# A change to a kernel

A Trainium2 kernel in Tile for eight cores. Each change is traced through the code before it is run; then its result is given, and at the end why.

## The inputs

From the reference program:

~~~python
D_MODEL = 1024
BATCH = 1
SEQ = 1024
DEPTH = 1
N_ATTN_HEADS = 8
HEAD_DIM = 64
ATTN_WIDTH = N_ATTN_HEADS * HEAD_DIM
N_CONV_GROUPS = 8
CONV_GROUP_DIM = 64
CONV_WIDTH = N_CONV_GROUPS * CONV_GROUP_DIM
CONV_KSIZE = 3
D_FF = 2816
Q_BLOCK = 128
N_SUBLAYERS = 3
N_MOD = 3
EPS = 1e-6
FFN_RES_WEIGHT = 0.5
MIX_IN_WIDTH = 3 * CONV_WIDTH + 3 * ATTN_WIDTH + 2 * D_MODEL
kernel_name = "hybrid_shortconv_stickbreaking_macaron_block"
_drawn_inputs = setup_float32
def setup_float32(seed: int = 0) -> dict:
    key = jax.random.key(0)
    ks = jax.random.split(key, 24)
    f32 = jnp.float32
    L, D = DEPTH, D_MODEL
    def nrm(k, shape, s):
        return jax.random.normal(k, shape, f32) * s
    return {
        "x": nrm(ks[0], (BATCH, SEQ, D), 1.0),
        "c": nrm(ks[1], (BATCH, D), 1.0),
        "w_ada": nrm(ks[2], (L, D, N_SUBLAYERS * N_MOD * D), 0.5 * D ** -0.5),
        "b_ada": nrm(ks[3], (L, N_SUBLAYERS * N_MOD * D), 0.02),
        "norm1_g": 1.0 + nrm(ks[4], (L, D), 0.02),
        "ffn1_w_gu": nrm(ks[5], (L, D, 2 * D_FF), D ** -0.5),
        "ffn1_w_down": nrm(ks[6], (L, D_FF, D), D_FF ** -0.5),
        "norm2_g": 1.0 + nrm(ks[7], (L, D), 0.02),
        "w_mix_in": nrm(ks[8], (L, D, MIX_IN_WIDTH), D ** -0.5),
        "b_merge": nrm(ks[9], (L, 2, D), 0.02),
        "conv_w": nrm(ks[10], (L, CONV_KSIZE, CONV_WIDTH), CONV_KSIZE ** -0.5),
        "w_conv_out": nrm(ks[11], (L, CONV_WIDTH, D), CONV_WIDTH ** -0.5),
        "w_attn_out": nrm(ks[12], (L, ATTN_WIDTH, D), ATTN_WIDTH ** -0.5),
        "w_out": nrm(ks[13], (L, D, D), D ** -0.5),
        "norm3_g": 1.0 + nrm(ks[14], (L, D), 0.02),
        "ffn2_w_gu": nrm(ks[15], (L, D, 2 * D_FF), D ** -0.5),
        "ffn2_w_down": nrm(ks[16], (L, D_FF, D), D_FF ** -0.5),
        "final_g": 1.0 + nrm(ks[17], (D,), 0.02),
    }
def setup_float32(seed=0):
    import zlib
    import numpy as np
    out = dict(_drawn_inputs(seed))
    spreads = {}
    factors = {'norm1_g': 8.0,
     'norm2_g': 7.217,
     'b_merge': 8.0,
     'norm3_g': 64.0,
     'final_g': 8.093,
     'w_attn_out': 3.04}
    for name, (base, spread) in spreads.items():
        noise = np.random.default_rng([zlib.crc32(name.encode()), seed]).standard_normal(out[name].shape)
        drawn = base * np.exp(spread * noise) if base else spread * noise
        out[name] = __import__('jax').numpy.asarray(drawn.astype(out[name].dtype))
    for name, factor in factors.items():
        out[name] = (out[name] * factor).astype(out[name].dtype)
    return out
def setup_inputs():
    return {k: jnp.asarray(v).astype(jnp.bfloat16) for k, v in setup_float32(0).items()}
~~~

## The kernel

This version passes the check below. Parts that the changes do not touch are left out, as marked.

~~~python
import contextlib
import itertools
import concourse.bass as bass
import concourse.tile as tile
from concourse import mybir
BF = mybir.dt.bfloat16
F32 = mybir.dt.float32
ALU = mybir.AluOpType
AF = mybir.ActivationFunctionType
AX = mybir.AxisListType
GROUPS = [list(range(8))]
ALL = ("core_a", "core_b", "hbm")
P = 128
H = 64
EPS = 1e-6
HS = 2816 // 8
HT = ((0, 128), (128, 128), (256, 96))
NEG = -1.0e30
def input_shard_spec():
    return {
        "x": (None, ALL, None),
        "c": (None, ALL),
        "w_ada": (None, ALL, None),
        "ffn1_w_down": (None, ALL, None),
        "ffn2_w_down": (None, ALL, None),
    }
def kernel(tc, ins, outs):
    nc = tc.nc
    pid = nc.sync.partition_id()
    pidv = nc.vector.partition_id()
    pidg = nc.gpsimd.partition_id()
    paced = []
    def load(out, in_, depth=0, eng=None, after=None):
        i = (eng or nc.sync).dma_start(out=out, in_=in_)
        prev = [after] if after is not None else []
        if depth:
            if len(paced) >= depth:
                prev.append(paced[-depth])
            paced.append(i)
        for p in prev:
            tc.add_manual_dep(i.ins, p.ins.name,
                              mybir.DependencyInfo(mybir.DependencyClass.Sync, mybir.DependencyReason.DATA),
                              reason="pace weight loads")
        return i
    with (
        tc.sbuf_pool(name="wp", bufs=1) as wp,
        tc.sbuf_pool(name="ap", bufs=1) as ap,
# ... lines 48 to 52 left out
    ):
# ... lines 54 to 56 left out
        def exchange(name, dst, sems, hold=None):
            if hold is not None:
                tc.hold_ready_signals(GROUPS, sent_by[hold].ins, stream=name)
            with tc.collective(replica_groups=GROUPS, shared_outs=[d[:] for d in dst], sems=sems, stream=name) as cc:
                with tc.issue_after(sent_by[order[-1]].ins) if order else contextlib.nullcontext():
                    yield cc
            sent_by[name] = cc.last_trigger
            order.append(name)
        def b1(name, shape=None, dt=F32):
            return pb.tile(shape or [P, 512], dt, name=name, tag="b1")
        def b2(name):
            return pa.tile([P, 1024], F32, name=name, tag="b2")
        xr = ap.tile([P, 1024], BF, name="xr", tag="t0")
        for c in range(2):
            load(xr[:, c * 512:(c + 1) * 512], ins["x"][0, :, c * 512:(c + 1) * 512])
        craw = ap.tile([P, 1], BF, name="craw")
        load(craw[:], ins["c"][0, :].rearrange("(p o) -> p o", o=1), eng=nc.scalar)
        wada = wp.tile([P, 9216], BF, name="wada", tag="Wg")
        load(wada[:, 0:2048], ins["w_ada"][0, :, 0:2048])
        vec = ap.tile([P, P], BF, name="vec")
        load(vec[0:72, :], ins["b_ada"][0, :].rearrange("(j p) -> j p", p=P))
        for i, nm in enumerate(("norm1_g", "norm2_g", "norm3_g")):
            load(vec[72 + 8 * i:80 + 8 * i, :], ins[nm][0, :].rearrange("(j p) -> j p", p=P))
        load(vec[96:112, :], ins["b_merge"][0, :, :].rearrange("t (j p) -> (t j) p", p=P), eng=nc.gpsimd)
        load(vec[112:124, :], ins["conv_w"][0, :, :].rearrange("t (j p) -> (t j) p", p=P), eng=nc.gpsimd)
        fgr = ap.tile([8, P], BF, name="fgr")
        load(fgr[:], ins["final_g"][:].rearrange("(j p) -> j p", p=P), eng=nc.gpsimd)
        def load_gu(nm, tag, depth=0):
            w = wp.tile([P, 8, 2, HS], BF, name=nm + "_s", tag=tag)
            src = ins[nm][0, :, :].rearrange("(k p) (g n) -> p k g n", p=P, g=2)
            for k in range(8):
                load(w[:, k, :, :], src[:, k, :, bass.ds(pid * HS, HS)], depth)
            return w
        def load_dn(nm, tag, depth=0, after=None):
            w = wp.tile([P, 3, 1024], BF, name=nm + "_s", tag=tag)
            src = ins[nm][0, :, :]
            for t in range(2):
                load(w[:, t, :], src[t * P:(t + 1) * P, :], depth, after=after if t == 0 else None)
            load(w[0:96, 2, :], src[256:352, :], depth)
            return w
        D = 3
        wgu1 = load_gu("ffn1_w_gu", "wgu1")
        wd1 = load_dn("ffn1_w_down", "wd1", D)
        for i in range(2048, 9216, 1024):
            load(wada[:, i:i + 1024], ins["w_ada"][0, :, i:i + 1024], D)
        ident = ap.tile([P, P], BF, name="ident")
        nc.gpsimd.memset(ident[:], 0.0)
        nc.gpsimd.affine_select(out=ident[:], in_=ident[:], pattern=[[-1, P]], compare_op=ALU.not_equal,
                                fill=1.0, base=0, channel_multiplier=1)
        nhalf = ap.tile([P, 1], F32, name="nhalf")
        nc.vector.memset(nhalf[:], -0.5)
        epst = ap.tile([P, 1], F32, name="epst")
        nc.vector.memset(epst[:], EPS)
        ones = ap.tile([P, P], BF, name="ones")
        nc.vector.memset(ones[:], 1.0)
        neg1 = ap.tile([P, P], BF, name="neg1")
        nc.vector.memset(neg1[:], -1.0)
        zer = ap.tile([P, P], BF, name="zer")
        nc.vector.memset(zer[:], 0.0)
        hsel = ap.tile([P, 2], F32, name="hsel")
        nc.vector.memset(hsel[:], 0.0)
        nc.vector.memset(hsel[0:64, 0:1], 1.0)
        nc.vector.memset(hsel[64:128, 1:2], 1.0)
        hmask = ap.tile([P, 1], F32, name="hmask")
        nc.vector.tensor_copy(hmask[:], hsel[:, bass.ds(pidv % 2, 1)])
        halo = ap.tile([P, 9, 8], F32, name="halo")
        nc.vector.memset(halo[:, 0, :], 0.0)
        tri = ap.tile([P, P], BF, name="tri")
        nc.gpsimd.affine_select(out=tri[:], in_=neg1[:], pattern=[[-1, P]], compare_op=ALU.is_gt,
                                fill=0.0, base=0, channel_multiplier=1)
        maskn = ap.tile([P, P], BF, name="maskn")
        nc.gpsimd.affine_select(out=maskn[:], in_=zer[:], pattern=[[1, P]], compare_op=ALU.is_gt,
                                fill=NEG, base=0, channel_multiplier=-1)
        scr = ap.tile([P, 1], F32, name="scr")
        def warm(n, bank=b1):
            ps = bank("warm")
            for i in range(n):
                nc.tensor.matmul(ps[:, 0:512].rearrange("p (a b) -> p a b", a=4), lhsT=zer[:],
                                 rhs=zer[:].unsqueeze(1).broadcast_to([P, 4, P]), start=True, stop=True)
        vecT = ap.tile([P, 124], F32, name="vecT")
        mod = ap.tile([P, 72], F32, name="mod")
        def ada_mm(lo, hi, tag):
            ps = b1("psada" + tag)
            for j in range(lo, hi):
                nc.tensor.matmul(ps[:, 2 * (j - lo):2 * (j - lo) + 2], lhsT=wada[:, j * P:(j + 1) * P], rhs=chl[:],
                                 start=True, stop=True)
            return lo, hi, tag, ps
        def ada_send(lo, hi, tag, ps, hold=None):
            n = hi - lo
            mine = ap.tile([P, n], F32, name="mine" + tag)
            mr = nc.vector.tensor_reduce(mine[:], ps[:, 0:2 * n].rearrange("p (n t) -> p n t", t=2), AX.X, ALU.add)
            every = ap.tile([P, 8, n], F32, name="every" + tag)
            with exchange("ada" + tag, [every], 1, hold) as cc:
                recv = cc.sems[0]
                inc = cc.remote_dma_broadcast_einops(every[:], mine[:], remote_sem=recv, repeat="R p f -> S p R f")
                cc.wait_inc(recv, inc, acquire=[every[:]])
            return lo, hi, every, mr
        def ada_sum(lo, hi, every, sent):
            red = ap.tile([P, hi - lo], F32, name="red%d" % lo)
            nc.vector.tensor_reduce(red[:], every[:].rearrange("p r f -> p f r"), AX.X, ALU.add)
            nc.vector.tensor_tensor(mod[:, lo:hi], red[:], vecT[:, lo:hi], ALU.add)
        def gscale(i):
            gs = ap.tile([P, 8], F32, name="gs%d" % i)
            nc.vector.scalar_tensor_tensor(gs[:], in0=mod[:, 24 * i + 8:24 * i + 16], scalar=1.0,
                                           in1=vecT[:, 72 + 8 * i:80 + 8 * i], op0=ALU.add, op1=ALU.mult)
            return gs
        def gate_half(i):
            gh = ap.tile([P, 8], F32, name="gh%d" % i)
            nc.vector.tensor_scalar(gh[:], mod[:, 24 * i + 16:24 * i + 24], 0.5, None, ALU.mult)
            return gh
        nc.scalar.activation(scr[:], epst[:], AF.Silu)
        junk = sp.tile([P, 1024], BF, name="junk", tag="w2", bufs=2)
        ssq = ap.tile([P, 5], F32, name="ssq")
        nc.vector.memset(ssq[:, 4:5], 1024 * EPS)
        cact = ap.tile([P, 1], F32, name="cact")
        for c in range(2):
            a, b, e = 512 * c, 512 * c + 256, 512 * c + 512
            nc.vector.tensor_tensor_reduce(junk[:, a:b], xr[:, a:b], xr[:, a:b], 1.0, 0.0, ALU.mult, ALU.add, ssq[:, 2 * c:2 * c + 1])
            nc.scalar.activation(junk[:, b:e], xr[:, b:e], AF.Square, accum_out=ssq[:, 2 * c + 1:2 * c + 2])
            if c == 0:
                nc.scalar.activation(cact[:], craw[:], AF.Silu)
        inv1 = ap.tile([P, 2], F32, name="inv1")
        nc.vector.tensor_reduce(inv1[:, 0:1], ssq[:], AX.X, ALU.add)
        nc.gpsimd.tensor_tensor(inv1[:, 1:2], inv1[:, 0:1], nhalf[:], ALU.pow)
        warm(8)
        chl = ap.tile([P, 2], BF, name="chl")
        nc.vector.tensor_copy(chl[:, 0:1], cact[:])
        nc.vector.tensor_tensor(chl[:, 1:2], cact[:], chl[:, 0:1], ALU.subtract)
        ada_a = ada_mm(0, 16, "a")
        xn = ap.tile([P, 1024], BF, name="xn", tag="t1")
        nc.vector.tensor_scalar(xn[:], xr[:], inv1[:, 1:2], 32.0, ALU.mult, ALU.mult)
        ada_a = ada_send(*ada_a)
        xnT = ap.tile([P, 8, P], BF, name="xnT", tag="t2")
        xnf = xnT[:].rearrange("p a b -> p (a b)")
        for c in range(2):
            pst = b1("pst", [P, 512], BF)
            for d in range(4):
                nc.tensor.transpose(pst[:, d * P:(d + 1) * P], xn[:, (4 * c + d) * P:(4 * c + d + 1) * P], ident[:])
            (nc.vector.tensor_copy, nc.scalar.copy)[c](xnf[:, c * 512:(c + 1) * 512], pst[:])
        psv = b1("psv", [P, P], BF)
        nc.tensor.transpose(psv[:, 0:124], vec[0:124, :], ident[0:124, 0:124])
        nc.vector.tensor_copy(vecT[:], psv[:, 0:124])
        xT = ap.tile([P, 8, P], BF, name="xT")
        pst2 = b1("pst2", [P, 1024], BF)
        for d in range(8):
            nc.tensor.transpose(pst2[:, d * P:(d + 1) * P], xr[:, d * P:(d + 1) * P], ident[:])
        nc.scalar.copy(xT[:].rearrange("p a b -> p (a b)"), pst2[:])
        psf = b1("psf", [P, 8], BF)
        nc.tensor.transpose(psf[:], fgr[:], ident[0:8, 0:8])
        ada_sum(*ada_a)
        gs1 = gscale(0)
        fgT = ap.tile([P, 8], F32, name="fgT")
        nc.vector.tensor_copy(fgT[:], psf[:])
        warm(4)
        def gather(src, dst, n, chunks, name, hold=None):
            m = 8 // chunks
            with exchange(name, [dst[:, n, :, :, :]], chunks, hold) as cc:
                incs = []
                for i in range(chunks):
                    s = slice(i * m, (i + 1) * m)
                    incs.append(cc.remote_dma_broadcast_einops(
                        dst[:, n, s, :, :], src[:, s, n * H:(n + 1) * H], remote_sem=cc.sems[i],
                        repeat="R p k f -> S p k R f"))
                for i in range(chunks):
                    cc.wait_inc(cc.sems[i], incs[i], acquire=[dst[:, n, i * m:(i + 1) * m, :, :]])
        xna = ap.tile([P, 2, 8, 8, H], BF, name="xna", tag="A2")
        gather(xnT, xna, 0, 4, "xg0")
        scp = ap.tile([P, 1], F32, name="scp")
        with tc.issue_after(sent_by["xg0"].ins):
            nc.gpsimd.tensor_copy(scp[:], hsel[:, bass.ds(pidg % 2, 1)])
        def mod1(n, k):
            v = xna[:, n, k, :, :].rearrange("p r f -> p (r f)")
            nc.vector.tensor_scalar(v, v, gs1[:, k:k + 1], mod[:, k:k + 1], ALU.mult, ALU.add)
        def table(func, after):
            nc.scalar.activation(scr[0:after.shape[0], :], after, func, scale=0.0, bias=epst[0:after.shape[0], :])
        def rows(n):
            return slice(n * H, (n + 1) * H)
        def cols(v, m, f):
            return v.unsqueeze(2).broadcast_to([P, m, f])
        def gate_up(u, wgu, hT, n, t, hooks={}, split=1, bias=None):
            h0, hn = HT[t]
            pg, pu = b1("pg"), b1("pu")
            for g, ps in ((0, pg), (1, pu)):
                for k in range(8):
                    nc.tensor.matmul(ps[0:hn, :], lhsT=wgu[:, k, g, h0:h0 + hn],
                                     rhs=u[:, n, k, :, :].rearrange("p r f -> p (r f)"), start=k == 0, stop=k == 7)
                    if (g, k) in hooks:
                        hooks[g, k]()
            silu_mul(hT, n, t, pg, pu, bias, split)
        def silu_mul(hT, n, t, pg, pu, bias=None, split=1, inv=None, between=None):
            hn = HT[t][1]
            sg = sp.tile([P, 1024], F32, name="sg", tag="spf", bufs=2)
# ... lines 249 to 253 left out
            for q in range(split):
                def part(v):
                    return v.rearrange("p (r f) -> p r f", f=H)[:, :, q * f:(q + 1) * f]
# ... lines 257 to 260 left out
                else:
# ... lines 262 to 264 left out
                    nc.vector.scalar_tensor_tensor(o, in0=u, scalar=bias[0:hn, 2 * t + 1:2 * t + 2], in1=s,
                                                   op0=ALU.add, op1=ALU.mult)
        def gate_up_first(u, wgu, hT, ready):
            ps = [[b1("pg"), b1("pu")] for t in range(2)]
            for k in range(8):
                ready(k)
                for t in range(2):
                    for g in range(2):
                        nc.tensor.matmul(ps[t][g][:], lhsT=wgu[:, k, g, t * P:(t + 1) * P],
                                         rhs=u[:, 0, k, :, :].rearrange("p r f -> p (r f)"), start=k == 0, stop=k == 7)
            for t in range(2):
                silu_mul(hT, 0, t, *ps[t])
        def gate_up_scaled(u, wgu, hT, t, bias, inv, hook=None, between=None):
            ps = [b1("pg"), b1("pu")]
            for k in range(8):
                for g in range(2):
                    nc.tensor.matmul(ps[g][:], lhsT=wgu[:, k, g, t * P:(t + 1) * P],
                                     rhs=u[:, 0, k, :, :].rearrange("p r f -> p (r f)"), start=k == 0, stop=k == 7)
                if hook is not None:
                    hook(k)
            silu_mul(hT, 0, t, *ps, bias=bias, inv=inv, between=between)
        def gate_up_rows(u, wgu, hT, n, between=None, scale=None):
            hr = sp.tile([P, 4, 96], BF, name="hr", tag="part", bufs=8)
            sg = sp.tile([P, 4, 96], F32, name="sg", tag="spf", bufs=2)
            for i in (0, 2):
                ps = pa.tile([P, 2, 256], F32, name="pgr", tag="b2")
                for b in range(2):
                    for k in range(8):
                        nc.tensor.matmul(ps[:, b, 0:192].rearrange("p (g n) -> p g n", g=2),
                                         lhsT=u[:, n, k, 2 * (i + b):2 * (i + b) + 2, :].rearrange("p r f -> p (r f)"),
                                         rhs=wgu[:, k, :, 256:352], start=k == 0, stop=k == 7)
                if scale is not None:
                    if i == 0:
                        w = sp.tile([P, 4, 192], F32, name="gw", tag="spf", bufs=2)
                    for b in range(2):
                        nc.vector.scalar_tensor_tensor(w[:, i + b, :], in0=ps[:, b, 0:192], scalar=scale[0][:, i + b:i + b + 1],
                                                       in1=scale[1][:], op0=ALU.mult, op1=ALU.add)
                    ps = w[:, i:i + 2, :]
                nc.scalar.activation(sg[:, i:i + 2, :], ps[:, :, 0:96], AF.Silu)
                if scale is None:
                    nc.vector.tensor_tensor(hr[:, i:i + 2, :], ps[:, :, 96:192], sg[:, i:i + 2, :], ALU.mult)
                if between is not None and i == 0:
                    between()
            if scale is not None:
                for i in (0, 2):
                    nc.vector.tensor_tensor(hr[:, i:i + 2, :], w[:, i:i + 2, 96:192], sg[:, i:i + 2, :], ALU.mult)
            def turn():
                pt = pa.tile([P, 512], BF, name="ptr", tag="b2")
                for b in range(4):
                    nc.tensor.transpose(pt[0:96, b * P:(b + 1) * P], hr[:, b, :], ident[:])
                nc.vector.tensor_copy(hT[0:96, 2, n, :], pt[0:96, :])
            return turn
        def down(hT, wd, rv, n, name, hold, hooks={}, f=H):
            copies = []
            with exchange(name, [rv], 48 if name == "d10" else 8, hold) as cc:
                incs = []
                pds = {}
                def mm(d, ts):
                    if d not in pds:
                        pds[d] = b1("pd", [P, 8, f])
                    for t in ts:
                        hn = HT[t][1]
                        nc.tensor.matmul(pds[d][:], lhsT=wd[0:hn, t, d * P:(d + 1) * P], rhs=hT[0:hn, t, n, :].rearrange("p (r f) -> p r f", f=H)[:, :, 0:f],
                                         start=t == 0, stop=t == 2)
# ... lines 329 to 332 left out
                for d in range(8):
                    mm(d, (2,) if d < 4 else (0, 1, 2))
                    pd = pds[d]
                    part = sp.tile([P, 8, f], BF, name="part", tag="part", bufs=8)
# ... lines 337 to 344 left out
        def residual(rs, rv, h, hprev, gh, sq, ds):
            f = rs.stop - rs.start
            def add(d, ysum):
                nc.vector.scalar_tensor_tensor(h[:, d, rs], in0=ysum[:], scalar=gh[:, d:d + 1],
                                               in1=hprev[:, d, rs], op0=ALU.mult, op1=ALU.add)
                if d % 2 and sq is not None:
                    nc.scalar.activation(sq[:, d - 1:d + 1, 0:f], h[:, d - 1:d + 1, rs], AF.Square)
            last = None
            for d in ds:
                ysum = sp.tile([P, f], F32, name="ysum", tag="ysum", bufs=3)
# ... lines 355 to 359 left out
        def residual_pe(n, recv, h, hprev, gh, sq, d0):
            ys = b1("ys", [P, 2, H])
            for d in range(2):
                for i in range(8):
                    nc.tensor.matmul(ys[:, d, :], lhsT=ident[:], rhs=recv[:, n, d0 + d, i, :], start=i == 0, stop=i == 7)
            def rest():
                for d in range(2):
                    nc.vector.scalar_tensor_tensor(h[:, d0 + d, rows(n)], in0=ys[:, d, :], scalar=gh[:, d0 + d:d0 + d + 1],
                                                   in1=hprev[:, d0 + d, rows(n)], op0=ALU.mult, op1=ALU.add)
                nc.scalar.activation(sq[:, d0:d0 + 2, :], h[:, d0:d0 + 2, rows(n)], AF.Square)
            return rest
        def new_sq():
            return sp.tile([P, 8, H], BF, name="sq", tag="sq", bufs=2)
        def scaled(h, gs, rs):
            f = rs.stop - rs.start
            t = sp.tile([P, 8, f], F32, name="hn", tag="w2", bufs=2)
            nc.vector.tensor_tensor(t[:], h[:, :, rs], cols(gs[:], 8, f), ALU.mult)
            return t
        def inverse_rms(sq, inv, rs, after=None):
            f = rs.stop - rs.start
            pss = b2("pss")
            for d in range(8):
                nc.tensor.matmul(pss[:, 0:f], lhsT=ones[:], rhs=sq[:, d, :], start=d == 0, stop=d == 7)
            rt = sp.tile([P, H], F32, name="rt", tag="rt", bufs=2)
            nc.scalar.activation(rt[:, 0:f], pss[:, 0:f], AF.Sqrt, scale=1.0 / 1024, bias=epst[:])
            if after is not None:
                table(after, rt[:, 0:1])
            nc.vector.reciprocal(inv[:, rs], rt[:, 0:f])
        def modulated(n, t, inv, i, u, m=4, eng=None):
            eng = eng or nc.vector
            ws = []
            for c in range(0, 8, m):
                w = u[:, c:c + m, rows(n)]
                if i is not None:
                    w = sp.tile([P, m, H], F32, name="mw", tag="ccs", bufs=2)[:]
                eng.tensor_tensor(w, t[:, c:c + m, :], inv[:, rows(n)].unsqueeze(1).broadcast_to([P, m, H]), ALU.mult)
                ws.append(w)
            for c in range(0, 8, m):
                if i is not None:
                    eng.tensor_tensor(u[:, c:c + m, rows(n)], ws[c // m],
                                            cols(mod[:, 24 * i + c:24 * i + c + m], m, H), ALU.add)
        h1 = ap.tile([P, 8, P], F32, name="h1", tag="hA")
        u2 = ap.tile([P, 8, P], BF, name="u2", tag="umod")
        inv2 = ap.tile([P, P], F32, name="inv2")
        hT1 = ap.tile([P, 3, 2, 512], BF, name="hT1", tag="hT")
        recv1 = ap.tile([P, 2, 8, 8, H], BF, name="recv1", tag="A4")
        gate_up_first(xna, wgu1, hT1, lambda k: mod1(0, k))
        turn = gate_up_rows(xna, wgu1, hT1, 0)
        hold = nc.gpsimd.tensor_copy(scp[0:96, :], wd1[0:96, 2, 1023:1024])
        with tc.issue_after(hold.ins):
            gather(xnT, xna, 1, 4, "xg1", "xg0")
        down(hT1, wd1, recv1[:, 0, :, :, :], 0, "d10", "xg0", {"pre": turn})
        for k in range(8):
            mod1(1, k)
        ada_b = ada_send(*ada_mm(16, 72, "b"), hold="xg0")
        sent = ada_b[3]
        ada_sum(*ada_b)
        gh1, gh2, gh3 = gate_half(0), gate_half(1), gate_half(2)
        gs2, gs3 = gscale(1), gscale(2)
        shl = ap.tile([P, 8, 2], BF, name="shl")
        nc.vector.tensor_copy(shl[:, :, 0], mod[:, 48:56])
        nc.vector.tensor_tensor(shl[:, :, 1], mod[:, 48:56], shl[:, :, 0], ALU.subtract)
        sq = new_sq()
        def residual_first(lo, hi):
            return lambda: residual(rows(0), recv1[:, 0, :, :, :], h1, xT, gh1, None, range(lo, hi))
        def square_first(lo, hi):
            for d in range(lo, hi, 2):
                nc.scalar.activation(sq[:, d:d + 2, :], h1[:, d:d + 2, rows(0)], AF.Square)
        def last_first():
            residual_first(7, 8)()
            nc.vector.tensor_tensor(hs[:], h1[:, :, rows(0)], cols(gs2[:], 8, H), ALU.mult)
        hs = sp.tile([P, 8, H], F32, name="hn", tag="w2", bufs=2)
        gate_up(xna, wgu1, hT1, 1, 0, hooks={(1, 7): residual_first(0, 4)})
        gate_up(xna, wgu1, hT1, 1, 1, hooks={(1, 7): residual_first(4, 6)})
        square_first(0, 6)
        residual_first(6, 7)()
        turn = gate_up_rows(xna, wgu1, hT1, 1, last_first)
        square_first(6, 8)
        table(AF.Sqrt, hT1[0:96, 1, 1, 0:1])
        def norm2_first():
            turn()
            inverse_rms(sq, inv2, rows(0))
            modulated(0, hs, inv2, 1, u2)
        copies = down(hT1, wd1, recv1[:, 1, :, :, :], 1, "d11", "adab", {"pre": norm2_first})
        wmi = ins["w_mix_in"][0, :, :].rearrange("(k p) n -> p k n", p=P)
        wcv = wp.tile([P, 8, 1536], BF, name="wcv", tag="Wconv")
        for k in range(8):
            load(wcv[:, k, :], wmi[:, k, 0:1536], 2 if k < 3 else D, after=sent if k == 1 else None)
        wqk = wp.tile([P, 8, 1024], BF, name="wqk", tag="Wqkv_a")
        for k in range(8):
            load(wqk[:, k, :], wmi[:, k, 1536:2560], D)
        wv = wp.tile([P, 8, 512], BF, name="wv", tag="Wqkv_b")
        for k in range(0, 8, 2):
            load(wv[:, k:k + 2, :], wmi[:, k:k + 2, 2560:3072], 2 if k < 4 else D, after=copies[7] if k == 2 else None)
        wgt = wp.tile([P, 8, 2048], BF, name="wgt", tag="Wg")
# ... lines 455 to 458 left out
        def column(ps, w, c0, c, n):
            for k in range(8):
                nc.tensor.matmul(ps[:, c, :], lhsT=w[:, k, c0 + c * P:c0 + (c + 1) * P],
                                 rhs=u2[:, k, rows(n)], start=k == 0, stop=k == 7)
        vc = ap.tile([P, 4, P + 2], F32, name="vc")
        cbs = ap.tile([P, 4, P], F32, name="cbs")
        def conv_steps(n):
# ... lines 466 to 468 left out
            ccs = sp.tile([P, 4, H], F32, name="ccs", tag="ccs", bufs=2)
            nc.scalar.copy(ccs[:], pcc[:, 0:4, :])
            yield lambda: nc.vector.tensor_tensor(vc[:, :, 2 + n * H:2 + (n + 1) * H], pcc[:, 4:8, :], ccs[:], ALU.mult)
            pcb = b1("pcb", [P, 4, H])
            for c in range(4):
# ... lines 474 to 477 left out
        th = ap.tile([P, 16, P], F32, name="th")
        def gate_steps(g):
            for n in range(2):
                pgt = b1("pgt", [P, 8, H])
                for c in range(8):
                    column(pgt, wgt, g * 1024, c, n)
                    if c == 7:
                        yield lambda n=n, pgt=pgt: nc.vector.tensor_tensor(
                            th[:, 8 * g:8 * g + 8, rows(n)], pgt[:], cols(vecT[:, 96 + 8 * g:104 + 8 * g], 8, H), ALU.add)
                    else:
                        yield
        def gate_tanh(gs, rs):
            t = th[:, gs, rs]
            nc.scalar.activation(t, t, AF.Tanh, scale=0.5)
        qks = ap.tile([P, 2, 4, 2, P], BF, name="qks", tag="hB")
        def qk_in(n):
            ps = [b1("pqk", [P, 4, H]) for g in range(2)]
            for g in (1, 0):
                for c in range(4):
                    column(ps[g], wqk, 512 * g, c, n)
                    yield
            nc.scalar.copy(qks[:, 1, :, :, rows(n)], ps[1][:].unsqueeze(2).broadcast_to([P, 4, 2, H]))
            nc.vector.tensor_copy(qks[:, 0, :, :, rows(n)], ps[0][:].unsqueeze(2).broadcast_to([P, 4, 2, H]))
        def step(g, n):
            for _ in range(n):
                next(g, None)
# ... lines 504 to 525 left out
        vs = ap.tile([P, 8, 64], BF, name="vs")
        vsc = nc.vector.tensor_copy(vs[:].rearrange("p a b -> p (a b)"), pv[:])
        qt = ap.tile([P, 8, P], BF, name="qt", tag="t0")
        kt = ap.tile([P, 8, P], BF, name="kt", tag="t1")
        vh = ap.tile([P, 8, 64], BF, name="vh")
        with exchange("qkv", [qt, kt, vh], 3, "d10") as cc:
            incs = []
            for i, (dst, src) in enumerate(((kt, qks[:, 1, :, :, :]), (qt, qks[:, 0, :, :, :]), (vh, vs[:]))):
                s = src.rearrange("p c t f -> p (c t) f") if i < 2 else src
                incs.append(cc.remote_dma_broadcast_einops(dst[:], s, remote_sem=cc.sems[i], rearrange="R p S f -> S p R f"))
            for i, dst in enumerate((kt, qt, vh)):
                cc.wait_inc(cc.sems[i], incs[i], acquire=[dst[:]])
        woo = ap.tile([P, 2, 4, 1024], BF, name="woo", tag="A2")
        wco, wao = woo[:, 0, :, :], woo[:, 1, :, :]
        for w, nm in ((wco, "w_conv_out"), (wao, "w_attn_out")):
            src = ins[nm][0, :, :].rearrange("(k p) n -> p k n", p=P)
            for k in range(4):
                load(w[:, k, :], src[:, k, :], 4, after=vsc if (nm, k) == ("w_conv_out", 0) else None)
        wgu2 = load_gu("ffn2_w_gu", "Wqkv_a", 5)
        wout = [wp.tile([P, 4, 1024], BF, name="wout0", tag="wgu1"), wp.tile([P, 4, 1024], BF, name="wout1", tag="wd1")]
        src = ins["w_out"][0, :, :].rearrange("(k p) n -> p k n", p=P)
        for k in range(8):
            load(wout[k // 4][:, k % 4, :], src[:, k, :], 4)
        qf = qt[:].rearrange("p r f -> p (r f)")
        kz = ap.tile([P, 1024], BF, name="kz", tag="t2")
        nc.vector.tensor_scalar(kz[:], kt[:].rearrange("p r f -> p (r f)"), hmask[:, 0:1], None, ALU.mult)
        conv1 = conv_steps(1)
        next(conv1)()
        hal = ap.tile([P, 4, 2], F32, name="hal")
        nc.vector.tensor_copy(hal[:], vc[:, :, P:P + 2])
        with exchange("halo", [halo[:, 1:9, :]], 1, "d11") as cc:
            i0 = cc.remote_dma_broadcast_einops(halo[:, 1:9, :], hal[:].rearrange("p a b -> p (a b)"),
                                                remote_sem=cc.sems[0], repeat="R p f -> S p R f")
            cc.wait_inc(cc.sems[0], i0, acquire=[halo[:, 1:9, :]])
        vv = ap.tile([P, 8, 2, 64], BF, name="vv")
        for i in range(2):
            nc.vector.tensor_copy(vv[:, :, i, :], vh[:])
        def banks(lo):
            return [(a, b) for a, b in ((lo, 512), (max(lo, 512), 1024)) if a < b]
        def segs(lo):
            return [(lo, lo + P)] + banks(lo + P)
        tris = ap.tile([P, 8192], BF, name="tris", tag="A4")
        spo = [sum(1024 - i * P for i in range(j)) - j * P for j in range(8)]
        sao = [4608 + sum(896 - i * P for i in range(j)) - (j + 1) * P for j in range(7)]
        att = wp.tile([P, 4608 + 4 * 1024], BF, name="att", tag="Wconv")
        def spt(j, a, b):
            return tris[:, spo[j] + a:spo[j] + b]
        def sall(j, a, b):
            return tris[:, sao[j] + a:sao[j] + b]
        att67 = ap.tile([P, 384], BF, name="att67")
        def dt(j, a, b):
            if j > 5:
                o = (j - 6) * P - j * P + (j - 6) * P
                return att67[:, o + a:o + b]
            return att[:, spo[j] + a:spo[j] + b]
        fill = itertools.chain(conv1, gate_steps(0), gate_steps(1))
        late = []
        def gates(n):
            for _ in range(n):
                evac = next(fill, None)
                if evac is not None:
                    late.append(evac)
        def evacuate():
            while late:
                late.pop(0)()
        ct = [sp.tile([P, 4, P], F32, name="ct", tag="w2", bufs=2) for i in range(2)]
        yc = ap.tile([P, 4, P], BF, name="yc")
        def tap(i):
            w = vecT[:, 112 + 4 * i:116 + 4 * i].unsqueeze(2).broadcast_to([P, 4, P])
            return nc.gpsimd.tensor_tensor(ct[min(i, 1)][:], vc[:, :, i:P + i], w, ALU.mult)
        def first():
            nc.gpsimd.tensor_copy(vc[:, :, 0:2], halo[:, bass.ds(pidg, 1), :].rearrange("p o (a b) -> p (o a) b", a=4))
            return tap(0)
        def acc():
            return nc.gpsimd.tensor_tensor(ct[0][:], ct[0][:], ct[1][:], ALU.add)
        conv_ops = [first, lambda: tap(1), acc, lambda: tap(2), acc]
        conv_done = []
        def pool_after(cast):
            with tc.issue_after(cast.ins):
                conv_done.append(conv_ops.pop(0)())
        for j in range(7, -1, -1):
            lo = j * P
            ps = b2("pz")
            for a, b in segs(lo):
                diag = a == lo
                nc.tensor.matmul(ps[:, a:b], lhsT=kz[:, lo:lo + P], rhs=qf[:, a:b], start=True, stop=not diag)
                if diag:
                    nc.tensor.matmul(ps[:, a:b], lhsT=ident[:], rhs=maskn[:], start=False, stop=True)
            spf = sp.tile([P, 1024], F32, name="spf", tag="spf", bufs=2)
            nc.scalar.activation(spf[:, lo:1024], ps[:, lo:1024], AF.Softplus, scale=0.125)
            nc.vector.scalar_tensor_tensor(dt(j, lo, 1024), in0=ps[:, lo:1024], scalar=0.125, in1=spf[:, lo:1024],
                                           op0=ALU.mult, op1=ALU.subtract)
            evacuate()
            with tc.issue_after(conv_done[-1].ins) if conv_done else contextlib.nullcontext():
                cast = nc.gpsimd.tensor_copy(spt(j, lo, 1024), spf[:, lo:1024])
            if j > 1:
                nc.vector.tensor_copy(sall(j - 1, lo, lo + P), spt(j, lo, lo + P))
                if j < 7:
                    nc.vector.tensor_tensor(sall(j - 1, lo + P, 1024), sall(j, lo + P, 1024), spt(j, lo + P, 1024), ALU.add)
            elif j == 0:
                with tc.issue_after(cast.ins):
                    nc.gpsimd.tensor_copy(sall(0, P, 2 * P), spt(1, P, 2 * P))
                    cast = nc.gpsimd.tensor_tensor(sall(0, 2 * P, 1024), sall(1, 2 * P, 1024), spt(1, 2 * P, 1024), ALU.add)
            if j < 5:
                pool_after(cast)
            gates((2, 2, 2, 3, 5, 6, 4, 0)[7 - j])
        table(AF.Exp, spf[:, 0:1])
        po = [b1("po0"), b1("po1")]
        nc.tensor.matmul(po[0][:], lhsT=zer[:], rhs=qf[:, 0:512], start=True, stop=False)
        def shift_bias(ts, psb):
            for t in ts:
                h0, hn = HT[t]
                for g in range(2):
                    for k in range(8):
                        nc.tensor.matmul(psb[0:hn, 2 * t + g, :], lhsT=wgu2[:, k, g, h0:h0 + hn], rhs=shl[:, k, :],
                                         start=k == 0, stop=k == 7)
        walk = (4, 3, 2, 1, 0, 5, 6, 7)
        def exponent(i):
            j = walk[i]
            lo = j * P
            ps = b2("pe")
            for a, b in segs(lo):
                if a > lo:
                    nc.tensor.matmul(ps[:, a:b], lhsT=neg1[:], rhs=sall(j, a, b), start=True, stop=False)
                nc.tensor.matmul(ps[:, a:b], lhsT=tri[:], rhs=spt(j, a, b), start=a == lo, stop=True)
            at = att[:, 4608 + (i % 4) * 1024:5632 + (i % 4) * 1024]
            arg = sp.tile([P, 1024], F32, name="arg", tag="spf", bufs=2)
            nc.vector.tensor_tensor(arg[:, lo:1024], ps[:, lo:1024], dt(j, lo, 1024), ALU.add)
            nc.scalar.activation(at[:, lo:1024], arg[:, lo:1024], AF.Exp)
            return at
        def weighted(i, at):
            j = walk[i]
            for a, b in banks(j * P):
                n = a // 512
                nc.tensor.matmul(po[n][:, a - n * 512:b - n * 512], lhsT=vv[:, j, :, :].rearrange("p a b -> p (a b)"),
                                 rhs=at[:, a:b], start=(j, n) == (4, 1), stop=j == (0, 7)[n])
        ats = [exponent(0)]
        gate_tanh(slice(0, 8), rows(0))
        gates(5)
        ats.append(exponent(1))
        for i in range(2, 8):
            gates((1, 1, 1, 0, 1, 0)[i - 2])
            ats.append(exponent(i))
            if i > 2:
                weighted(i - 3, ats[i - 3])
            if i == 5:
                evacuate()
        gates(1)
        weighted(5, ats[5])
        weighted(6, ats[6])
        with tc.issue_after(conv_done[-1].ins):
            nc.gpsimd.tensor_tensor(yc[:], cbs[:], ct[0][:], ALU.mult)
        def outproj(w, y, n, d0, name):
            ps = b1(name, [P, 4, H])
            for d in range(4):
                for k in range(4):
                    nc.tensor.matmul(ps[:, d, :], lhsT=w[:, k, (d0 + d) * P:(d0 + d + 1) * P], rhs=y[:, k, rows(n)],
                                     start=k == 0, stop=k == 3)
            return ps
        def gated(g, d0, ps, n):
            t = th[:, 8 * g + d0:8 * g + d0 + 4, rows(n)]
            nc.vector.scalar_tensor_tensor(t, in0=t, scalar=1.0, in1=ps[:], op0=ALU.add, op1=ALU.mult)
        def conv_out(n):
            for d0 in (0, 4):
                gated(0, d0, outproj(wco, yc, n, d0, "pya"), n)
        os_ = ap.tile([P, 8, P], BF, name="os_", tag="t2")
        of = os_[:].rearrange("p a b -> p (a b)")
        nc.scalar.copy(of[:, 0:512], po[0][:])
        gate_tanh(slice(0, 8), rows(1))
        gate_tanh(slice(8, 16), rows(0))
        weighted(7, ats[7])
        nc.vector.tensor_copy(of[:, 512:1024], po[1][:])
        og = ap.tile([P, 8, P], BF, name="og", tag="t0")
        with exchange("og", [og], 1) as cc:
            i0 = cc.remote_dma_broadcast_einops(og[:], os_[:], remote_sem=cc.sems[0], rearrange="R p S f -> S p R f")
            cc.wait_inc(cc.sems[0], i0, acquire=[og[:]])
        og2 = ap.tile([P, 4, P], BF, name="og2")
        ogv = og[:].rearrange("p (a t) f -> p a t f", t=2)
        conv_out(0)
        gates(5)
        evacuate()
        gate_tanh(slice(8, 16), rows(1))
        conv_out(1)
        nc.vector.tensor_copy(og2[0:64, :, :], ogv[0:64, :, 0, :])
        i = nc.vector.tensor_copy(og2[64:128, :, :], ogv[64:128, :, 1, :])
        wd2 = load_dn("ffn2_w_down", "Wqkv_b", 4, i)
        bias3 = ap.tile([P, 6], F32, name="bias3")
        psb = pa.tile([P, 6, 2], F32, name="psb", tag="b2")
        shift_bias(range(3), psb)
        h2 = ap.tile([P, 8, P], F32, name="h2", tag="hB")
        inv3 = ap.tile([P, P], F32, name="inv3")
        u3 = ap.tile([P, 8, P], BF, name="u3", tag="t0")
        u3a = wp.tile([P, 2, 8, 8, H], BF, name="u3a", tag="Wconv")
        mg = ap.tile([P, 8, P], BF, name="mg", tag="t1")
        def merged(n, d0):
            gated(1, d0, outproj(wao, og2, n, d0, "pyb"), n)
            (nc.vector, nc.gpsimd)[n].tensor_tensor(mg[:, d0:d0 + 4, rows(n)], th[:, d0:d0 + 4, rows(n)], th[:, 8 + d0:12 + d0, rows(n)], ALU.add)
        hs1 = sp.tile([P, 8, H], F32, name="hn", tag="w2", bufs=2)
        inva = ap.tile([P, 8, H], F32, name="inva", tag="t2")
        sqs = [new_sq() for n in range(2)]
        def mixed(n, d0):
            pw = b1("pw", [P, 4, H])
            for d in range(d0, d0 + 4):
                for k in range(8):
                    nc.tensor.matmul(pw[:, d - d0, :], lhsT=wout[k // 4][:, k % 4, d * P:(d + 1) * P],
                                     rhs=mg[:, k, rows(n)], start=k == 0, stop=k == 7)
            hd = h2[:, d0:d0 + 4, rows(n)]
            def rest():
                w = sp.tile([P, 4, H], F32, name="rw", tag="ccs", bufs=2)
                nc.vector.tensor_tensor(w[:], pw[:], cols(gh2[:, d0:d0 + 4], 4, H), ALU.mult)
                nc.vector.tensor_tensor(hd, w[:], h1[:, d0:d0 + 4, rows(n)], ALU.add)
                nc.scalar.activation(sqs[n][:, d0:d0 + 4, :], hd, AF.Square)
            def scale():
                o = u3[:, d0:d0 + 4, rows(0)] if n == 0 else hs1[:, d0:d0 + 4, :]
                nc.vector.tensor_tensor(o, hd, cols(gs3[:, d0:d0 + 4], 4, H), ALU.mult)
# ... lines 741 to 753 left out
        inverse_rms(sqs[0], inv3, rows(0))
        with exchange("inv", [inva], 1, "og") as cc:
            i0 = cc.remote_dma_broadcast_einops(inva[:], inv3[:, rows(0)], remote_sem=cc.sems[0], repeat="R p f -> S p R f")
            cc.wait_inc(cc.sems[0], i0, acquire=[inva[:]])
# ... lines 758 to 761 left out
        hT2 = ap.tile([P, 3, 2, 512], BF, name="hT2", tag="hT")
        recv2 = ap.tile([P, 2, 8, 8, H], BF, name="recv2", tag="A4")
        h3 = ap.tile([P, 8, P], F32, name="h3", tag="hA")
        inv4 = ap.tile([P, P], F32, name="inv4")
        oT = ap.tile([P, 8, P], BF, name="oT", tag="t2")
        oall = [wp.tile([H, 8, 1024], BF, name="oall0", tag="Wg"), wp.tile([40, 8, 1024], BF, name="oall1", tag="Wconv"),
                wp.tile([24, 8, 1024], BF, name="oall2", tag="Wqkv_a")]
        outv = outs[0][0, :, :].rearrange("(r p) d -> p r d", p=P)
        late_out = []
        def write_out(i, sq, rs, after=None, mid=None):
            f = rs.stop - rs.start
            nc.vector.tensor_tensor(oT[:, :, rs], h3[:, :, rs], cols(fgT[:], 8, f), ALU.mult)
            pss = b2("pso")
            for d in range(8):
                nc.tensor.matmul(pss[0:f, 0:1], lhsT=sq[:, d, 0:f], rhs=ones[:, 0:1], start=d == 0, stop=d == 7)
            rt = sp.tile([P, H], F32, name="rt", tag="rt", bufs=2)
# ... lines 778 to 783 left out
            def send():
                orow = sp.tile([H, 1024], BF, name="orow", tag="w2", bufs=2)
                for c in range(2):
# ... lines 787 to 791 left out
                    else:
                        nc.scalar.activation(orow[0:f, 512:1024], pt[0:f, :], AF.Copy, scale=rt[0:f, 1:2])
                with exchange("out%d" % i, [oall[i]], 1, "d21a" if i else "ug1") as cc:
                    i0 = cc.remote_dma_broadcast_einops(oall[i][:], orow[0:f, :], remote_sem=cc.sems[0], repeat="R p f -> S p R f")
                    cc.wait_inc(cc.sems[0], i0, acquire=[oall[i][:]])
                if i == 0:
                    nc.sync.dma_start(out=outv[0:H // 2], in_=oall[0][0:H // 2])
                    late_out.append(lambda after: load(outv[H // 2:H], oall[0][H // 2:H], after=after))
                else:
                    nc.sync.dma_start(out=outv[rs], in_=oall[i][:])
# ... lines 802 to 807 left out
        def down_last(name):
            with exchange(name, [rb], 4, "ug1") as cc:
                incs = []
                for c in range(4):
# ... lines 812 to 819 left out
                    part = sp.tile([P, 8, 2, F1], BF, name="part", tag="part", bufs=8)
# ... lines 821 to 827 left out
        def reduce_few(rs, d0, m, part, sq):
            f = rs.stop - rs.start
            ys = b1("ys", [P, m, f])
            part(ys)
            def rest():
                w = sp.tile([P, m, f], F32, name="rw", tag="ccs", bufs=2)
                nc.vector.tensor_tensor(w[:], ys[:], cols(gh3[:, d0:d0 + m], m, f), ALU.mult)
                nc.vector.tensor_tensor(h3[:, d0:d0 + m, rs], w[:], h2[:, d0:d0 + m, rs], ALU.add)
                nc.scalar.activation(sq[:, d0:d0 + m, 0:f], h3[:, d0:d0 + m, rs], AF.Square)
            return rest
        def part0(ys):
            for d in range(2):
                for i in range(8):
                    nc.tensor.matmul(ys[:, d, :], lhsT=ident[:], rhs=ra[:, 6 + d, i, :], start=i == 0, stop=i == 7)
        def part1(c0):
            def run(ys):
                for c in range(2):
                    for i in range(8):
                        nc.tensor.matmul(ys[:, 2 * c:2 * c + 2, :].rearrange("p a b -> p (a b)"), lhsT=ident[:],
                                         rhs=rb[:, c0 + c, i, :, :].rearrange("p e f -> p (e f)"), start=i == 0, stop=i == 7)
            return run
        def norm3_rest(k):
            if k != 5:
                return
            inverse_rms(sqs[1], inv3, rows(1), AF.Silu)
            modulated(1, hs1, inv3, 2, u3, eng=nc.gpsimd)
            gather(u3, u3a, 1, 4, "ug1", "og")
        invc = ap.tile([P, 4], F32, name="invc")
        brow = sp.tile([P, 192], F32, name="brow", tag="ccs", bufs=2)
        bhl = ap.tile([96, 2, 2], BF, name="bhl")
        invr = inva[:].rearrange("p r f -> p (r f)")
        def row_scales():
            w = sp.tile([P, 4, P], F32, name="dg", tag="w2", bufs=2)
            nc.vector.tensor_tensor(w[:], invr.rearrange("p (b f) -> p b f", b=4), ident[:].unsqueeze(1).broadcast_to([P, 4, P]), ALU.mult)
            nc.vector.tensor_reduce(invc[:], w[:], AX.X, ALU.add)
        nc.vector.tensor_copy(bhl[:, :, 0], bias3[0:96, 4:6])
        nc.vector.tensor_tensor(bhl[:, :, 1], bias3[0:96, 4:6], bhl[:, :, 0], ALU.subtract)
        bl = sp.tile([96, 4, P], BF, name="bl", tag="part", bufs=8)
# ... lines 866 to 879 left out
        emits = []
        gate_up(u3a, wgu2, hT2, 1, 1, {(0, 3): lambda: emits.append(write_out(0, sq, rows(0), AF.Silu)),
                                       (1, 4): lambda: emits[0]()})
        turn = gate_up_rows(u3a, wgu2, hT2, 1)
        table(AF.Sqrt, hT2[0:96, 1, 1, 0:1])
# ... lines 885 to 896 left out
~~~

## The check

Each version is built for the chip and then run in the instruction-level simulator with its race detector on. The run must end, and the outputs must be finite and agree with the reference within bounds. A version can fail by a data race, a semaphore race, a deadlock, NaN or inf, wrong values, a read of memory that it has not written, or a refusal by the build. The simulator fills memory that was never written with NaN and refuses most reads of bytes that still belong to an earlier tile. Tile gives a tile its slot at its first write; tiles of one tag take their slots in the order in which the code first writes them, while other ready work may be reordered; a deadlock over slots is found when the kernel is built.

## Change 1, to the kernel above

~~~diff
--- before.py
+++ after.py
@@ -121,12 +121,6 @@
         nc.vector.tensor_copy(hmask[:], hsel[:, bass.ds(pidv % 2, 1)])
         halo = ap.tile([P, 9, 8], F32, name="halo")
         nc.vector.memset(halo[:, 0, :], 0.0)
-        tri = ap.tile([P, P], BF, name="tri")
-        nc.gpsimd.affine_select(out=tri[:], in_=neg1[:], pattern=[[-1, P]], compare_op=ALU.is_gt,
-                                fill=0.0, base=0, channel_multiplier=1)
-        maskn = ap.tile([P, P], BF, name="maskn")
-        nc.gpsimd.affine_select(out=maskn[:], in_=zer[:], pattern=[[1, P]], compare_op=ALU.is_gt,
-                                fill=NEG, base=0, channel_multiplier=-1)
         scr = ap.tile([P, 1], F32, name="scr")
         def warm(n, bank=b1):
             ps = bank("warm")
@@ -177,7 +171,14 @@
                 nc.scalar.activation(cact[:], craw[:], AF.Silu)
         inv1 = ap.tile([P, 2], F32, name="inv1")
         nc.vector.tensor_reduce(inv1[:, 0:1], ssq[:], AX.X, ALU.add)
-        nc.gpsimd.tensor_tensor(inv1[:, 1:2], inv1[:, 0:1], nhalf[:], ALU.pow)
+        i = nc.gpsimd.tensor_tensor(inv1[:, 1:2], inv1[:, 0:1], nhalf[:], ALU.pow)
+        tri = ap.tile([P, P], BF, name="tri")
+        maskn = ap.tile([P, P], BF, name="maskn")
+        with tc.issue_after(i.ins):
+            nc.gpsimd.affine_select(out=tri[:], in_=neg1[:], pattern=[[-1, P]], compare_op=ALU.is_gt,
+                                    fill=0.0, base=0, channel_multiplier=1)
+            nc.gpsimd.affine_select(out=maskn[:], in_=zer[:], pattern=[[1, P]], compare_op=ALU.is_gt,
+                                    fill=NEG, base=0, channel_multiplier=-1)
         warm(8)
         chl = ap.tile([P, 2], BF, name="chl")
         nc.vector.tensor_copy(chl[:, 0:1], cact[:])
@@ -205,8 +206,6 @@
         nc.tensor.transpose(psf[:], fgr[:], ident[0:8, 0:8])
         ada_sum(*ada_a)
         gs1 = gscale(0)
-        fgT = ap.tile([P, 8], F32, name="fgT")
-        nc.vector.tensor_copy(fgT[:], psf[:])
         warm(4)
         def gather(src, dst, n, chunks, name, hold=None):
             m = 8 // chunks
@@ -403,7 +402,12 @@
         inv2 = ap.tile([P, P], F32, name="inv2")
         hT1 = ap.tile([P, 3, 2, 512], BF, name="hT1", tag="hT")
         recv1 = ap.tile([P, 2, 8, 8, H], BF, name="recv1", tag="A4")
-        gate_up_first(xna, wgu1, hT1, lambda k: mod1(0, k))
+        fgT = ap.tile([P, 8], F32, name="fgT")
+        def ready(k):
+            mod1(0, k)
+            if k == 0:
+                nc.vector.tensor_copy(fgT[:], psf[:])
+        gate_up_first(xna, wgu1, hT1, ready)
         turn = gate_up_rows(xna, wgu1, hT1, 0)
         hold = nc.gpsimd.tensor_copy(scp[0:96, :], wd1[0:96, 2, 1023:1024])
         with tc.issue_after(hold.ins):
@@ -558,8 +562,6 @@
                                                 remote_sem=cc.sems[0], repeat="R p f -> S p R f")
             cc.wait_inc(cc.sems[0], i0, acquire=[halo[:, 1:9, :]])
         vv = ap.tile([P, 8, 2, 64], BF, name="vv")
-        for i in range(2):
-            nc.vector.tensor_copy(vv[:, :, i, :], vh[:])
         def banks(lo):
             return [(a, b) for a, b in ((lo, 512), (max(lo, 512), 1024)) if a < b]
         def segs(lo):
@@ -628,7 +630,10 @@
                     cast = nc.gpsimd.tensor_tensor(sall(0, 2 * P, 1024), sall(1, 2 * P, 1024), spt(1, 2 * P, 1024), ALU.add)
             if j < 5:
                 pool_after(cast)
-            gates((2, 2, 2, 3, 5, 6, 4, 0)[7 - j])
+            if j == 4:
+                for i in range(2):
+                    nc.vector.tensor_copy(vv[:, :, i, :], vh[:])
+            gates((2, 2, 2, 3, 5, 6, 4, 1)[7 - j])
         table(AF.Exp, spf[:, 0:1])
         po = [b1("po0"), b1("po1")]
         nc.tensor.matmul(po[0][:], lhsT=zer[:], rhs=qf[:, 0:512], start=True, stop=False)
@@ -670,7 +675,7 @@
                 weighted(i - 3, ats[i - 3])
             if i == 5:
                 evacuate()
-        gates(1)
+        gates(2)
         weighted(5, ats[5])
         weighted(6, ats[6])
         with tc.issue_after(conv_done[-1].ins):
@@ -702,7 +707,6 @@
         og2 = ap.tile([P, 4, P], BF, name="og2")
         ogv = og[:].rearrange("p (a t) f -> p a t f", t=2)
         conv_out(0)
-        gates(5)
         evacuate()
         gate_tanh(slice(8, 16), rows(1))
         conv_out(1)
~~~

### Trace

1. Hunks in order.
 - (a) The early `tri` and `maskn` tiles with their two `affine_select` calls are removed.
 - (b) They return after the GpSimd `pow`, whose handle is now bound to `i`, inside `tc.issue_after(i.ins)`.
 - (c) The `fgT` tile and its copy out of `psf` (tag b1, PSUM) leave the place after `gscale(0)`.
 - (d) `fgT` is made before `gate_up_first`, and its copy runs inside `ready(k)` at k == 0.
 - (e) The two `vv` copies from `vh` leave the place before the attention loop.
 - (f) They return in the loop at j == 4. The last gate count of that loop goes from 0 to 1.
 - (g) `gates(1)` becomes `gates(2)`.
 - (h) `gates(5)` after `conv_out(0)` is removed, and `evacuate()` stays.

2. Hunks a and b: who writes `tri` and `maskn` before their first read? `tri` is read in `exponent` and `maskn` in the `pz` loop, both far below the new place. The sources `neg1` and `zer` are vector memsets traced earlier and never rewritten, so Tile places the cross-engine wait. Tags, shapes and arguments are unchanged, and both operands are SBUF, which GpSimd may access. The edge from `issue_after` is of the NoSync kind on GpSimd. `pow` needs `inv1[:, 0:1]` and `nhalf`, neither of which depends on `tri`, so the added edge gives no cycle. The Trainium skill's GPSIMD page warns that consecutive Pool instructions are no barrier between cores. Here neither select reads what `pow` wrote, so nothing rests on that order.

3. Does binding `i` at kernel scope hurt a closure? `load`, `gscale`, `gate_half`, `tap`, `exponent`, `weighted` and `write_out` have their own `i`. The later `i = nc.vector.tensor_copy(og2...)` is bound just before `load_dn(..., i)`. The `for i in range(2)` now inside the j loop ends before anything there uses `i` again. There is no stale use in the printed lines.

4. Hunks c and d: `psf` now keeps its b1 bank longer. Can the slots lock? The pool sizes are on left-out lines. The skill's PSUM page gives 8 banks of 2 KiB per partition, and a `b2` tile takes two. Four b1 and two b2 would fill PSUM exactly, so take four b1 slots as the tight case. Order of first writes: `psf`, then `warm(4)`, then at k = 0 `pg`, `pu`, `pg`, `pu`.
 - `warm` is never read, so it is released after its last matmul.
 - With `psf` held, three slots serve `pg0`, `pu0` and `pg1`. `pu1` needs the slot of `psf`.
 - That slot frees at `nc.vector.tensor_copy(fgT[:], psf[:])`, which is traced in `ready(0)` before the k = 0 matmuls.
 - The copy needs only the `psf` transpose, with inputs `fgr` and `ident`. If vector keeps code order it also follows `mod1(0, 0)`, which waits on the `xg0` receive and on `gs1`. Neither needs a `pg` or `pu` bank.
 
 The wait is therefore one way and the fourth tile gets its bank.

5. Does the wait of `mod1(0, 0)` on other cores bring a cross-core cycle through that bank? `xg0` sends `xnT`, evacuated from `pst` earlier, and `ada_a` is sent before that. No send that precedes `xg0` depends on `psf` being free. For k = 1 to 7 the hook does only `mod1`. `fgT` is read only in `write_out`, long after, with the same name and shape [P, 8]. PSUM read by vector is legal, as before. Closed by the order inside `ready`.

6. Could the late copy collide with PE on the bank of `psf`? Tile gives two live tiles no common bank, and the next owner waits on the release. `psf` gets no further PE write after its one transpose.

7. Hunks e and f: `vv` is first read in `weighted(0, ...)`, called at i == 3 in the exponent loop, after `po` is made. The j loop runs 7, 6, 5, 4, 3, 2, 1, 0, so j == 4 is met exactly once and both halves `vv[:, :, 0, :]` and `vv[:, :, 1, :]` are written. `vh` is received under `acquire=[dst[:]]` in the `qkv` exchange, has its own tag, and is not rewritten. The neighbours on vector at j == 4 are the `sall` copy and add before, and the j == 3 `scalar_tensor_tensor` after. Neither touches `vv` or `vh`. Vector at j == 4 waits on nothing that needs `vv`, so no cycle forms.

8. Hunks f, g and h: does `fill` still run to its end? `gate_steps` yields 8 columns for each of two n, so 16 per g and 32 in all. `conv1` has had its first yield taken by `next(conv1)()`. The rest of `conv_steps` is partly left out: `pcb` with `for c in range(4)`, which visibly suggests 4 further items, though the unseen lines could hold another. Taking 4 gives a total of 36.
 - Before: 2+2+2+3+5+6+4+0 = 24, then 5 gives 29, the exponent loop 1+1+1+0+1+0 = 4 gives 33, then 34, then 39; the last three calls return None.
 - Now: 25, 30, 34, then `gates(2)` gives 36 exactly.
 
 The cumulative 20 at j == 2 equals 4 + 16, the end of `gate_steps(0)`, which agrees with 4. Two items were outstanding at 34, and the change moves exactly two.

9. First, middle and last evacuations. Item 4 (end of `conv1`) comes at j == 6, items 12 and 20 inside the j loop, at the same trips as before. Item 28 (g = 1, n = 0) falls in `gates(5)` after `exponent(0)` and is popped by `evacuate()` at i == 5. It feeds `gate_tanh(slice(8, 16), rows(0))`, traced later. Item 36, the lambda writing `th[:, 8:16, rows(1)]`, is put in `late` by `gates(2)`. The kept `evacuate()` after `conv_out(0)` pops it, and only then comes `gate_tanh(slice(8, 16), rows(1))`. So no row of `th` is read unwritten under this count.

10. Do b1 banks suffice with the last `pgt` finished earlier? Its first column is item 29, still in `gates(5)` in both versions. First writes go: `pgt` of (1, 0), `po0`, `pgt` of (1, 1), `po1`, then `pya` twice. Four are live at most, and (1, 0) is freed at i == 5, `po0` and `po1` after their copies into `of`. `pya` in `conv_out(0)` thus finds banks without the evacuation that follows it. Item 25 at j == 0 only adds a column to an already open `pgt`, a separate column group written with start on k == 0. Each column group closes its eight matmuls before the next opens, so the clearing of bits described on the PSUM page harms no partial sum.

11. Weighing. The moves keep a writer before each reader, and the longer hold of `psf` ends at a copy that needs no later bank. The riskiest access is the tanh of `th[:, 8:16, rows(1)]`, which needs item 36; it is closed by `gates(2)` followed by the kept `evacuate()`. The doubt left is the unseen yield count in `conv_steps`: a fifth item would leave that quarter unwritten before its tanh reads it. The forecast is that the version passes.

Verdict before the run: it passes the check (chance of passing: 88 in 100).

### Result

The version passed the check.

## Why change 1 passed

A near version deadlocked:

~~~text
concourse.bass_interp.DeadlockException: Deadlock detected!
Tile pu_298 (needed by I-303, InstMatmult from kernel.py::272) is waiting for a slot of tag 'b1' of pool 'pb' (bufs=4); all of that tag's slots are held by pg_295, pg_297, psf_264, pu_296.
If the tiles on a line above must be live at the same time, raise bufs= for their tag or give some of them another tag.
Core 0, ins I-305, InstMatmult from kernel.py::272 deadlocked waiting for instruction I-303, InstMatmult from kernel.py::272 to start in instruction I-305
Core 0, ins I-306, InstMatmult from kernel.py::272 deadlocked waiting for instruction I-305, InstMatmult from kernel.py::272 to start in instruction I-306
[cut]
~~~

From that version to this one:

~~~diff
--- before.py
+++ after.py
@@ -403,7 +403,10 @@
         hT1 = ap.tile([P, 3, 2, 512], BF, name="hT1", tag="hT")
         recv1 = ap.tile([P, 2, 8, 8, H], BF, name="recv1", tag="A4")
-        gate_up_first(xna, wgu1, hT1, lambda k: mod1(0, k))
         fgT = ap.tile([P, 8], F32, name="fgT")
-        nc.vector.tensor_copy(fgT[:], psf[:])
+        def ready(k):
+            mod1(0, k)
+            if k == 0:
+                nc.vector.tensor_copy(fgT[:], psf[:])
+        gate_up_first(xna, wgu1, hT1, ready)
         turn = gate_up_rows(xna, wgu1, hT1, 0)
         hold = nc.gpsimd.tensor_copy(scp[0:96, :], wd1[0:96, 2, 1023:1024])
~~~

`psf` is one of the four b1 tiles. Change 1 keeps it live past `warm(4)`, until the copy into `fgT`. `gate_up_first` then first-writes four more b1 tiles, in the order `pg`, `pu`, `pg`, `pu`. With `psf` held, only three slots are left.

In the near version the copy `nc.vector.tensor_copy(fgT[:], psf[:])` stood after the whole `gate_up_first` call, so also after its `silu_mul` vector work. The message gives `bufs=4` and the holders pg_295, pg_297, psf_264 and pu_296, and I-303 wants pu_298: exactly the second `pu`. Why the copy never ran first is likely its place behind vector work that needs that `pu`. The message is cut before it names this.

Here `ready(0)` traces the copy after `mod1(0, 0)` and before the k = 0 matmuls. It needs the `psf` transpose and, if vector keeps code order, `mod1(0, 0)`; neither needs a later b1 bank. `psf` is released and the fourth tile gets its slot.

The rule is from the message, the check's text and Tile's release after all accessors: a slot frees only when its holder's last access, read or write, can run before the tile waiting for it. In the starting kernel the copy stood before `warm(4)`. Chip behaviour was not run.

The trace in hindsight. The forecast was right. Step 4 decided it: it took four b1 slots, found that `pu1` "needs the slot of `psf`", and closed this on the copy in `ready(0)`. The message confirms the four slots and the same holders. The gate counts recount correctly: 24, 29, 33, 34, 39 before and 25, 30, 34, 36 now. Step 8 rested on left-out lines of `conv_steps`, taking 4 remaining items; the passing run settles that no unwritten part of `th` was read in the simulator. Step 4's pool size was a guess that the message settles. Step 11 named the tanh of `th` as the riskiest access, while the near version broke at `psf`, which step 11 mentions only as closed.

To carry over. When a PSUM tile's only reader is moved later, count the first writes of that tag between the old and new place against `bufs`. Then check that the reader neither waits on, nor where its engine keeps code order stands behind, work that needs the tile waiting for the held slot or that itself stands behind that tile's first write.
